# A change to a kernel

A Trainium2 kernel in raw Bass. Each change is traced through the code before it is run; then its result is given, and at the end why.

## The inputs

From the reference program:

~~~python
D_MODEL = 1024
BATCH = 1
SEQ = 256
DEPTH = 2
D_MIX = D_MODEL
DIFF_WIDTH = D_MIX // 2
DSA_WIDTH = D_MIX - DIFF_WIDTH
DIFF_HEADS = 4
DIFF_V_DIM = DIFF_WIDTH // DIFF_HEADS
DIFF_QK_DIM = DIFF_V_DIM // 2
DSA_HEADS = 4
DSA_HEAD_DIM = DSA_WIDTH // DSA_HEADS
IDX_HEADS = 8
IDX_DIM = 64
INDEX_TOPK = 256
ROPE_THETA = 500000.0
ROPE_FRACTION = 4
Q_BLOCK = 128
NORM_EPS = 1e-6
SUBLN_EPS = 1e-5
LN_EPS = 1e-6
SPLIT_SIZES = (
    DIFF_WIDTH, DIFF_WIDTH, DIFF_WIDTH, DIFF_WIDTH,
    DSA_WIDTH, DSA_WIDTH, DSA_WIDTH, DSA_WIDTH,
    IDX_HEADS * IDX_DIM, IDX_DIM, IDX_HEADS,
)
N_IN = sum(SPLIT_SIZES)
SPLIT_OFFSETS = [int(o) for o in np.cumsum(SPLIT_SIZES)[:-1]]
kernel_name = 'hybrid_diffattn_dsa_parallel_heads'
_drawn_inputs = setup_inputs
def setup_inputs(seed: int = 0) -> dict:
    key = jax.random.key(seed)
    ks = jax.random.split(key, 14)
    nrm = jax.random.normal
    f32 = jnp.float32
    return {
        'x': nrm(ks[0], (BATCH, SEQ, D_MODEL), f32),
        'positions': jnp.arange(SEQ, dtype=jnp.int32),
        'pre_norm_w': 1.0 + 0.02 * nrm(ks[1], (DEPTH, D_MODEL), f32),
        'post_norm_w': 1.0 + 0.02 * nrm(ks[2], (DEPTH, D_MODEL), f32),
        'w_in': nrm(ks[3], (DEPTH, D_MODEL, N_IN), f32) * D_MODEL ** -0.5,
        'w_out': nrm(ks[4], (DEPTH, D_MIX, D_MODEL), f32) * D_MIX ** -0.5,
        'lambda_q1': 0.1 * nrm(ks[5], (DEPTH, DIFF_QK_DIM), f32),
        'lambda_k1': 0.1 * nrm(ks[6], (DEPTH, DIFF_QK_DIM), f32),
        'lambda_q2': 0.1 * nrm(ks[7], (DEPTH, DIFF_QK_DIM), f32),
        'lambda_k2': 0.1 * nrm(ks[8], (DEPTH, DIFF_QK_DIM), f32),
        'diff_subln_w': 1.0 + 0.02 * nrm(ks[9], (DEPTH, DIFF_V_DIM), f32),
        'idx_k_norm_w': 1.0 + 0.02 * nrm(ks[10], (DEPTH, IDX_DIM), f32),
        'idx_k_norm_b': 0.02 * nrm(ks[11], (DEPTH, IDX_DIM), f32),
    }
def setup_inputs(seed=0):
    import zlib
    import numpy as np
    out = dict(_drawn_inputs(seed))
    spreads = {}
    factors = {}
    for name, (base, spread) in spreads.items():
        noise = np.random.default_rng([zlib.crc32(name.encode()), seed]).standard_normal(out[name].shape)
        drawn = base * np.exp(spread * noise) if base else spread * noise
        out[name] = __import__('jax').numpy.asarray(drawn.astype(out[name].dtype))
    for name, factor in factors.items():
        out[name] = (out[name] * factor).astype(out[name].dtype)
    return out
~~~

## The kernel

This version passes the check below. Parts that the changes do not touch are left out, as marked.

~~~python
from contextlib import ExitStack
import numpy as np
import concourse.bass as bass
from concourse import mybir
F32 = mybir.dt.float32
F32R = mybir.dt.float32r
I32 = mybir.dt.int32
ALU = mybir.AluOpType
ACT = mybir.ActivationFunctionType
AX = mybir.AxisListType
P = 128
DEPTH = 2
SEQ = 256
D_MODEL = 1024
WIDTH = 512
HEADS = 4
E = WIDTH // HEADS
DIFF_QK = E // 2
IDX_HEADS = 8
IDX_DIM = WIDTH // IDX_HEADS
N_IN = 9 * WIDTH + IDX_DIM + IDX_HEADS
TOPK = min(256, SEQ // 4)
ROPE_THETA = 500000.0
ROPE_FRACTION = 4
NORM_EPS, SUBLN_EPS, LN_EPS = 1e-6, 1e-5, 1e-6
BLOCKS = SEQ // P
KT = D_MODEL // P
FIRST_TILES = 2
WARM_UP = 10
HALF = KT // 2
PRE_N = DEPTH * KT + DEPTH
XT_N = PRE_N + KT * SEQ
NEG = -1e30
TAKEN = -3e38
TAKEN_ABOVE = -2e38
IQ, DG, TAIL, SG, DQ, DK, SQ, SK, DV, SV = range(10)
COLUMNS = [(8, WIDTH), (3, WIDTH), (9, IDX_DIM + IDX_HEADS), (7, WIDTH), (0, WIDTH), (1, WIDTH),
           (4, WIDTH), (5, WIDTH), (2, WIDTH), (6, WIDTH)]
CHUNKS = len(COLUMNS)
IN_UNITS = 2 * CHUNKS
UNITS = IN_UNITS + 4
GROUPS = BLOCKS * CHUNKS
RING = 4
assert UNITS % RING == 0
TAIL_GROUP, TAIL_BACK = BLOCKS * TAIL, BLOCKS * TAIL + 1
TAIL_N = COLUMNS[TAIL][1]
REST = [(c, b) for c in range(2, CHUNKS) for b in range(BLOCKS)]
def order(layer):
    return ([(0, 0), (0, 1), (1, 0), (1, 1)] if layer == 0 else [(0, 0), (1, 0), (0, 1), (1, 1)]) + REST
def place(layer, chunk, b):
    return order(layer).index((chunk, b))
HD = DIFF_QK // ROPE_FRACTION // 2
HS = E // ROPE_FRACTION // 2
NF = HD + HS
ROW = dict(lq1=DIFF_QK, lk1=DIFF_QK, lq2=DIFF_QK, lk2=DIFF_QK, ik_w=IDX_DIM, ik_b=IDX_DIM,
           post=D_MODEL, lam_init=1, one_minus=1)
AT = {}
for _name, _n in ROW.items():
    AT[_name] = (sum(ROW[x] for x in AT), sum(ROW[x] for x in AT) + _n)
ROW_N = sum(ROW.values())
T_IQ, T_IK, T_DQ, T_DK, T_SQ, T_PD0, T_PD1A = 4, 6, 7, 9, 11, 13, 14
T_SK, T_PD1B, T_MD0, T_PS0, T_MD1, T_PS1A, T_PS1B, T_MS0, T_MS1 = 15, 17, 18, 19, 20, 21, 22, 23, 24
T_USES = 25
S_IDX, S_DIFF0, S_DIFF1, S_DSA0, S_DSA1 = 0, 6, 8, 12, 13
S_USES = 15
class Count:
    def __init__(self, sem, per_layer, before=0):
        self.sem, self.per_layer, self.before = sem, per_layer, before
    def at(self, layer, n):
        return layer * self.per_layer + (self.before + n)
def build_trunk(nc, x, x_t, positions, freqs, rows, w_in, w_out, out):
    ctx = ExitStack()
    with ctx:
        def sb(name, shape, dt=F32):
            return ctx.enter_context(nc.sbuf_tensor(name, shape, dt))
        def pb(name, shape, dt=F32):
            return ctx.enter_context(nc.psum_tensor(name, shape, dt))
        def sem(name):
            return ctx.enter_context(nc.semaphore(name))
        def count(name, per_layer, before=0):
            return Count(sem(name), per_layer, before)
# ... lines 82 to 89 left out
        gate = sb("gate", [P, BLOCKS, 2, WIDTH])
        nat = sb("nat", [P, 2, BLOCKS, WIDTH])
        v_diff = sb("v_diff", [P, BLOCKS, WIDTH])
        v_dsa = sb("v_dsa", [P, BLOCKS, WIDTH])
# ... lines 94 to 102 left out
        pbuf = xt[:, PRE_N:XT_N].rearrange("p (a n) -> p a n", n=WIDTH)
        pT = sb("pT", [P, 3, WIDTH])
        mixn = sb("mixn", [P, 2, WIDTH])
        work = [sb("work0", [P, P]), sb("work1", [P, SEQ])]
        top8 = sb("top8", [P, 8])
# ... lines 108 to 130 left out
        A = [pb("bank_a0", [P, WIDTH]), pb("bank_a1", [P, WIDTH])]
        S = [pb("bank_s0", [P, WIDTH]), pb("bank_s1", [P, WIDTH])]
        T = [pb("bank_t0", [P, WIDTH]), pb("bank_t1", [P, WIDTH])]
        O = [pb("bank_o0", [P, WIDTH]), pb("bank_o1", [P, WIDTH])]
        Y = [[A[1], A[0]], S]
# ... lines 136 to 153 left out
        x_ready = count("x_ready", 2 * BLOCKS, -2 * BLOCKS)
# ... lines 155 to 163 left out
        x_squared = count("x_squared", 2)
# ... lines 165 to 167 left out
        ry_ready = count("ry_ready", 2)
# ... lines 169 to 186 left out
        dve_chain = count("dve_chain", DVE_STEPS)
        pool_setup = sem("pool_setup")
        def chunk_width(u):
            return COLUMNS[u // 2][1] if u < IN_UNITS else WIDTH
        def unit(ring, u):
            return ring[:, u % RING, :, 0:chunk_width(u)]
        def weights(layer, u):
            if u < IN_UNITS:
                part, width = COLUMNS[u // 2]
                k0, c0, w = u % 2 * HALF * P, part * WIDTH, w_in
            else:
                width = WIDTH
                k0, c0, w = (u - IN_UNITS) // 2 * HALF * P, (u - IN_UNITS) % 2 * WIDTH, w_out
            return w[layer, k0:k0 + HALF * P, c0:c0 + width].rearrange("(k p) n -> p k n", p=P)
        def param(name):
            a, b = AT[name]
            return prm[:, a:b]
        def bank_of(layer, g):
            if layer == 0 and g in (2, 3):
                return S[g - 2]
            return A[(g if g < TAIL_BACK else g - 1) % 2]
        pre = xt[:, 0:DEPTH * KT].rearrange("p (l k) -> p l k", l=DEPTH)
        subln_in = xt[:, DEPTH * KT:PRE_N]
        def x_at(b, k):
            return PRE_N + ((k // FIRST_TILES * BLOCKS + b) * FIRST_TILES + k % FIRST_TILES) * P
        def piece(ring, u, i):
            return ring[:, u, FIRST_TILES * i:FIRST_TILES * (i + 1), :]
        y_w = pbuf[:, :, :].rearrange("p (b a) n -> p b (a n)", b=BLOCKS)
        tail_t = pbuf[0:TAIL_N, 2, 0:SEQ]
        ik_tmp = pbuf[:, 1, 0:2 * BLOCKS * 2 * HD].rearrange("p (t b d) -> p t b d", t=2, b=BLOCKS)
# ... lines 217 to 220 left out
            def turned(i):
                sp.dma_start(xt[:, cuts[i]:cuts[i + 1]], x_t[:, cuts[i]:cuts[i + 1]]).then_inc(xt_landed[i], 16)
# ... lines 223 to 255 left out
        def _(pe):
            def turn_x(layer, b):
                for n in range(2):
                    pe.wait_ge(x_ready.sem, x_ready.at(layer, 2 * b + n + 1))
                    pe.wait_ge(t_drained.sem, t_drained.at(layer, 2 * b + n - 1))
                    for k in range(HALF):
                        at = (HALF * n + k) * P
                        mm = pe.transpose(T[n][:, k * P:(k + 1) * P], xres[:, b, at:at + P], ident[:, :])
                    mm.then_inc(t_filled.sem, 1)
            def body(layer):
                def bank_t(j):
                    if layer or j >= T_IQ + 2:
                        pe.wait_ge(t_drained.sem, t_drained.at(layer, j - 1))
                    return T[j % 2]
                def bank_s(j):
                    if j < 2:
                        pe.wait_ge(y_read.sem, y_read.at(layer, 0))
                    else:
                        pe.wait_ge(s_freed.sem, s_freed.at(layer, j - 1))
                    return S[j % 2]
                def turn(j, parts):
                    bank = bank_t(j)
                    for n, part in enumerate(parts):
                        mm = pe.transpose(bank[:, n * P:(n + 1) * P], part, ident[:, :])
                    mm.then_inc(t_filled.sem, 1)
                def turn_nat(j, slot, rope):
                    pe.wait_ge(rope_done.sem, rope_done.at(layer, rope))
                    for n in range(2):
                        turn(j + n, [nat[:, slot, b, f * P:(f + 1) * P] for f in (2 * n, 2 * n + 1) for b in range(BLOCKS)])
                def part_of(g, half):
                    chunk, b = order(layer)[g]
# ... lines 287 to 307 left out
                            def step(x, w, b, start=False, stop=False):
                                for kk in ks:
                                    mm = pe.matmul(A[b][:, :], x[:, HALF * half + kk, b * P:(b + 1) * P], w[:, half, kk, :],
                                                   start=start and kk == 0, stop=stop and kk == HALF - 1)
                                return mm
# ... lines 313 to 336 left out
                def first(g):
                    if layer == 0 and g < 4:
                        pass
                    elif g < 2:
                        pe.wait_ge(y_read.sem, y_read.at(layer, -1))
                    else:
                        pe.wait_ge(proj_moved.sem, proj_moved.at(layer, g - 2 if g == TAIL_BACK + 1 else g - 1))
                    mm = part_of(g, 0)
                    if order(layer)[g][1] == 1:
                        mm.then_inc(first_half_used.sem, 1)
                def second(g):
                    part_of(g, 1).then_inc(proj_done.sem, 1)
                def tail_products():
                    bank = bank_of(layer, TAIL_GROUP)[0:TAIL_N, 0:SEQ]
                    pe.wait_ge(proj_moved.sem, proj_moved.at(layer, TAIL_GROUP - 1))
                    for half in range(2):
                        u = 2 * TAIL + half
                        pe.wait_ge(lo_done.sem, lo_done.at(layer, u + 1))
                        for i, (w, x) in enumerate(((w_hi, h_hi), (w_hi, h_lo), (w_lo, h_hi))):
                            for kk in range(HALF):
                                mm = pe.matmul(bank, unit(w, u)[:, kk, :], x[:, HALF * half + kk, :],
                                               start=half == 0 and i == 0 and kk == 0,
                                               stop=half == 1 and i == 2 and kk == HALF - 1)
                        mm.then_inc((first_half_used if half == 0 else proj_done).sem, 1)
                def tail_back():
                    pe.wait_ge(proj_moved.sem, proj_moved.at(layer, TAIL_GROUP + 1))
                    for b in range(BLOCKS):
                        mm = pe.transpose(bank_of(layer, TAIL_BACK)[:, b * TAIL_N:(b + 1) * TAIL_N],
                                          tail_t[:, b * P:(b + 1) * P], ident[0:TAIL_N, 0:TAIL_N])
                    mm.then_inc(proj_done.sem, 1)
                def index_logits(j, b, pairs):
                    banks, n = (bank_s(j), bank_s(j + 1)), P * (b + 1)
                    for i, pair in enumerate(pairs):
                        for odd in range(2):
                            rows_h = slice(IDX_DIM * odd, IDX_DIM * (odd + 1))
                            mm = pe.matmul(banks[odd][:, i * n:(i + 1) * n], iqT[rows_h, pair, b * P:(b + 1) * P],
                                           ikT[rows_h, 0:n], start=True, stop=True)
                            if i == len(pairs) - 1:
                                mm.then_inc(s_filled.sem, 1)
                def diff_scores(j, b, heads):
                    banks, n = (bank_s(j), bank_s(j + 1)), P * (b + 1)
                    for i, h in enumerate(heads):
                        for m in range(2):
                            rows_m = slice(DIFF_QK * m, DIFF_QK * (m + 1))
                            mm = pe.matmul(banks[m][:, i * n:(i + 1) * n], dqT[rows_m, h, b * P:(b + 1) * P],
                                           dkT[rows_m, h, 0:n], start=True, stop=True)
                            if i == len(heads) - 1:
                                mm.then_inc(s_filled.sem, 1)
                def dsa_scores(j, b, heads):
                    bank, n = bank_s(j), P * (b + 1)
                    for i, h in enumerate(heads):
                        mm = pe.matmul(bank[:, i * n:(i + 1) * n], sqT[:, h, b * P:(b + 1) * P],
                                       skT[:, h, 0:n], start=True, stop=True)
                    mm.then_inc(s_filled.sem, 1)
                def turn_probs(j, use, b, heads):
                    n = P * (b + 1)
                    turn(j, [pbuf[:, use % 4, i * n + t * P:i * n + (t + 1) * P] for i in range(heads) for t in range(b + 1)])
                def values(o, b, v, tiles, drained, moved):
                    pe.wait_ge(t_drained.sem, t_drained.at(layer, drained))
                    pe.wait_ge(proj_moved.sem, proj_moved.at(layer, moved))
                    pe.wait_ge(mixn_ready.sem, mixn_ready.at(layer, o - 1))
                    for h, parts in enumerate(tiles):
                        for t, part in enumerate(parts):
                            mm = pe.matmul(O[o % 2][:, h * E:(h + 1) * E], part, v[:, t, h * E:(h + 1) * E],
                                           start=(t == 0), stop=(t == len(parts) - 1))
                    mm.then_inc(o_filled.sem, 1)
                def slot(i, n):
                    return pT[:, i, n * P:(n + 1) * P]
                def turn_mix(j, i, o):
                    pe.wait_ge(mixn_ready.sem, mixn_ready.at(layer, o + 1))
                    turn(j, [mixn[:, i, k * P:(k + 1) * P] for k in range(HALF)])
                def out_part(half, b, n):
                    x_hi, x_lo = (m_hi, m_lo) if half == 0 else (h_hi, h_lo)
                    u, tok = IN_UNITS + 2 * half + n, slice(b * P, (b + 1) * P)
                    bank = Y[b][n][:, :]
                    pe.wait_ge(lo_done.sem, lo_done.at(layer, u + 1))
                    for i, (x, w) in enumerate(((x_hi, w_hi), (x_lo, w_hi), (x_hi, w_lo))):
                        for kk in range(HALF):
                            mm = pe.matmul(bank, x[:, kk, tok], w[:, u % RING, kk, :], start=half == 0 and i == 0 and kk == 0,
                                           stop=half == 1 and i == 2 and kk == HALF - 1)
                    return mm
# ... lines 418 to 519 left out
        def _(act):
            def split_hi(layer, u):
                if u >= RING:
                    v = u - RING
                    if v % 2 == 0:
                        act.wait_ge(first_half_used.sem, first_half_used.at(layer, v // 2 + 1))
                    else:
                        last = TAIL_GROUP if v // 2 == TAIL else place(layer, v // 2, 1)
                        act.wait_ge(proj_done.sem, proj_done.at(layer, last + 1))
                act.wait_ge(raw_landed[u % RING].sem, raw_landed[u % RING].at(layer, 16 * (u // RING + 1)))
                act.activation(unit(w_hi, u), unit(raw, u), ACT.Copy).then_inc(hi_done.sem, 1)
            def x_hi(layer, b):
                for n in range(2):
                    j = 2 * b + n
                    act.wait_ge(t_drained.sem, t_drained.at(layer, j + 1))
                    act.activation(h_hi[:, HALF * n:HALF * (n + 1), b * P:(b + 1) * P],
                                   pT[:, j % 3, :].rearrange("p (k t) -> p k t", k=HALF), ACT.Copy).then_inc(h_hi_done.sem, 1)
            def square_x(layer, b):
                if layer:
                    act.wait_ge(x_ready.sem, x_ready.at(layer, 2 * b + 2))
                else:
                    act.wait_ge(x_landed[b], 16)
                act.activation(nat[:, b, :, :].rearrange("p a n -> p (a n)"), xres[:, b, :], ACT.Square,
                               accum_out=ms_x[:, b:b + 1]).then_inc(x_squared.sem, 1)
            def turned(b, q):
                for k in range(FIRST_TILES * q, FIRST_TILES * (q + 1)):
                    ins = act.activation(h_hi[:, k, b * P:(b + 1) * P], xt[:, x_at(b, k):x_at(b, k) + P], ACT.Copy, scale=pre[:, 0, k:k + 1])
                ins.then_inc(turned_hi, 1)
            def body(layer):
                def move(g):
# ... lines 550 to 561 left out
                    dst = {DG: gate[:, b, 0, :], SG: gate[:, b, 1, :], DV: v_diff[:, b, :],
                           SV: v_dsa[:, b, :], IQ: nat[:, 0, b, :], DQ: nat[:, 1, b, :], DK: nat[:, 0, b, :],
                           SQ: nat[:, 1, b, :], SK: nat[:, 0, b, :]}[chunk]
                    if g == place(layer, 0, b):
                        act.wait_ge(rx_ready.sem, rx_ready.at(layer, b + 1))
                    act.activation(dst, bank_of(layer, g)[:, 0:width], ACT.Silu if chunk in (DG, SG) else ACT.Copy,
                                   scale=rx[:, b:b + 1]).then_inc(proj_moved.sem, 1)
                def relu(j):
                    act.wait_ge(s_filled.sem, s_filled.at(layer, j + 1))
                    if j >= 4:
                        act.wait_ge(idx_used.sem, idx_used.at(layer, j - 3))
                    act.activation(pbuf[:, j % 4, :], S[j % 2][:, :], ACT.Relu).then_inc(s_freed.sem, 1)
                def exps(j, b, n_rows):
                    n, r = P * (b + 1), 4 * (j % 4)
                    act.wait_ge(s_freed.sem, s_freed.at(layer, j + 1))
                    for i in range(n_rows):
                        terms = pbuf[:, j % 4, i * n:(i + 1) * n]
                        ins = act.activation(terms, terms, ACT.Exp, scale=-1.0,
                                             bias=neg_max[:, r + i:r + i + 1], accum_out=sums[:, r + i:r + i + 1])
                    ins.then_inc(exps_done.sem, 1)
                def square_o(b):
                    act.wait_ge(o_filled.sem, o_filled.at(layer, b + 1))
                    for h in range(HEADS):
                        ins = act.activation(mixn[:, b, h * E:(h + 1) * E], O[b][:, h * E:(h + 1) * E], ACT.Square,
                                             accum_out=ms_o[:, HEADS * b + h:HEADS * b + h + 1])
                    ins.then_inc(o_squared.sem, 1)
                def square_y(b, n):
                    if (b, n) == (1, 0):
                        act.wait_ge(out_unit_used.sem, out_unit_used.at(layer, 3))
                    else:
                        act.wait_ge(y_done.sem, y_done.at(layer, b + 1))
                    act.activation(nat[:, b, n, :], Y[b][n][:, :], ACT.Square,
                                   accum_out=ep[:, 2 * b + n:2 * b + n + 1]).then_inc(y_squared.sem, 1)
                act.wait_ge(y_done.sem, y_done.at(layer, 0))
# ... lines 596 to 654 left out
                exps(13, 1, 2)
                exps(14, 1, 2)
                square_o(1)
                move(18)
                split_hi(layer, 22)
                move(19)
                split_hi(layer, 23)
                square_y(0, 0)
                square_y(0, 1)
                if layer < DEPTH - 1:
                    act.wait_ge(out_unit_used.sem, out_unit_used.at(layer, 1))
                    split_hi(layer + 1, 0)
                    act.wait_ge(out_unit_used.sem, out_unit_used.at(layer, 2))
                    split_hi(layer + 1, 1)
                    act.wait_ge(out_unit_used.sem, out_unit_used.at(layer, 3))
                    split_hi(layer + 1, 2)
                square_y(1, 0)
                if layer < DEPTH - 1:
                    x_hi(layer + 1, 0)
                square_y(1, 1)
                if layer < DEPTH - 1:
                    square_x(layer + 1, 0)
            act.wait_ge(neg_half_ready, 1)
            act.activation(spare, neg_half[:, 0:1], ACT.Sin)
            act.wait_ge(xt_landed[0], 16)
            turned(0, 0)
            act.wait_ge(xt_landed[1], 16)
            turned(1, 0)
            act.wait_ge(xt_landed[2], 16)
            turned(0, 1)
            act.wait_ge(raw_landed[0].sem, 16)
            act.activation(piece(w_hi, 0, 1), piece(raw, 0, 1), ACT.Copy).then_inc(hi_done.sem, 1)
            turned(1, 1)
            act.wait_ge(xt_landed[3], 16)
            turned(0, 2)
            act.wait_ge(piece_landed[1], 16)
            act.activation(piece(w_hi, 1, 0), piece(raw, 1, 0), ACT.Copy).then_inc(piece_hi[1], 1)
            turned(1, 2)
            act.wait_ge(xt_landed[4], 16)
            turned(0, 3)
            act.wait_ge(raw_landed[1].sem, 16)
            act.activation(piece(w_hi, 1, 1), piece(raw, 1, 1), ACT.Copy).then_inc(hi_done.sem, 1)
            turned(1, 3)
            split_hi(0, 2)
            for layer in range(DEPTH):
                body(layer)
        @block.vector
        def _(dve):
            steps = [0]
            def split_lo(layer, u):
                dve.wait_ge(hi_done.sem, hi_done.at(layer, u + 1))
                dve.tensor_tensor(unit(w_lo, u), unit(raw, u), unit(w_hi, u).bitcast(F32), ALU.subtract).then_inc(lo_done.sem, 1)
            def drain_x(layer, b):
                for n in range(2):
                    j = 2 * b + n
                    dve.wait_ge(t_filled.sem, t_filled.at(layer, j + 1))
                    if j == 3:
                        dve.wait_ge(h_lo_done.sem, h_lo_done.at(layer, 1))
                    w = pre[:, layer, HALF * n:HALF * (n + 1)][:, :, None].to_broadcast([P, HALF, P])
                    dve.tensor_tensor(pT[:, j % 3, :].rearrange("p (k t) -> p k t", k=HALF),
                                      T[j % 2][:, :].rearrange("p (k t) -> p k t", k=HALF), w, ALU.mult).then_inc(t_drained.sem, 1)
                for n in range(2):
                    j = 2 * b + n
                    dve.wait_ge(h_hi_done.sem, h_hi_done.at(layer, j + 1))
                    part = (slice(None), slice(HALF * n, HALF * (n + 1)), slice(b * P, (b + 1) * P))
                    dve.tensor_tensor(h_lo[part], pT[:, j % 3, :].rearrange("p (k t) -> p k t", k=HALF),
                                      h_hi[part].bitcast(F32), ALU.subtract).then_inc(h_lo_done.sem, 1)
            def body(layer):
                steps[0] = 0
                def mark(ins):
                    steps[0] += 1
                    ins.then_inc(dve_chain.sem, 1)
                def settle():
                    dve.wait_ge(dve_chain.sem, dve_chain.at(layer, steps[0]))
                def link(ins):
                    mark(ins)
                    settle()
                def drain(j, dst, scale=None):
                    dve.wait_ge(t_filled.sem, t_filled.at(layer, j + 1))
                    if scale is None:
                        ins = dve.tensor_copy(dst, T[j % 2][:, 0:dst.free_size()])
                    else:
                        ins = dve.tensor_scalar(dst, T[j % 2][:, :], scale, None, ALU.mult)
                    ins.then_inc(t_drained.sem, 1)
                def drain_pair(j, dst, scale=None):
                    for n in range(2):
                        drain(j + n, dst[:, 2 * n:2 * n + 2, :].rearrange("p f t -> p (f t)"), scale)
                def drain_mix(j, dst_hi, dst_lo, b, weight=None):
                    dve.wait_ge(t_filled.sem, t_filled.at(layer, j + 1))
                    part = (slice(None), slice(0, HALF), slice(b * P, (b + 1) * P))
                    src = T[j % 2][:, :].rearrange("p (k t) -> p k t", k=HALF)
                    if weight is None:
                        link(dve.tensor_copy(dst_hi[part], src))
                        ins = dve.tensor_tensor(dst_lo[part], src, dst_hi[part].bitcast(F32), ALU.subtract)
                    else:
                        link(dve.tensor_scalar(dst_hi[part], src, weight, None, ALU.mult))
                        ins = dve.scalar_tensor_tensor(out=dst_lo[part], in0=src, scalar=weight, in1=dst_hi[part].bitcast(F32),
                                                       op0=ALU.mult, op1=ALU.subtract)
                    ins.then_inc(t_drained.sem, 1)
                def index_key():
                    dve.wait_ge(proj_moved.sem, proj_moved.at(layer, place(layer, TAIL, 1) + 1))
                    for b in range(BLOCKS):
                        mark(dve.bn_stats(ik_st[:, 6 * b:6 * b + 6], ikn[:, b, 0:IDX_DIM]))
                    mark(dve.tensor_scalar(iw.rearrange("p (b h) -> p b h", b=BLOCKS), ikn[:, :, IDX_DIM:IDX_DIM + IDX_HEADS],
                                           IDX_HEADS ** -0.5 * IDX_DIM ** -0.5, None, ALU.mult))
                    settle()
                    for b in range(BLOCKS):
                        ins = dve.bn_aggr(ik_mv[:, 2 * b:2 * b + 2], ik_st[:, 6 * b:6 * b + 6])
                        if b == 0:
                            mark(ins)
                    ins.then_inc(ik_var.sem, 1)
                    dve.wait_ge(ik_rstd.sem, ik_rstd.at(layer, 1))
                    k = ik2[:, :, 0, :]
                    for b in range(BLOCKS):
                        mark(dve.tensor_scalar(ik2[:, b, 0, :], ikn[:, b, 0:IDX_DIM], ik_mv[:, 2 * b:2 * b + 1],
                                               ik_r[:, b:b + 1], ALU.subtract, ALU.mult))
                    settle()
                    wide = [P, BLOCKS, IDX_DIM]
                    link(dve.tensor_tensor(k, k, param("ik_w")[:, None, :].to_broadcast(wide), ALU.mult))
                    link(dve.tensor_tensor(k, k, param("ik_b")[:, None, :].to_broadcast(wide), ALU.add))
                    cos = tab[:, 0, :].rearrange("p (b h d) -> p b h d", b=BLOCKS, d=2 * HD)[:, :, 0, :]
                    sin = tab[:, 1, :].rearrange("p (b h d) -> p b h d", b=BLOCKS, d=2 * HD)[:, :, 0, :]
                    c = ik_tmp[:, 0]
                    s = ik_tmp[:, 1]
                    mark(dve.tensor_tensor(c, k[:, :, 0:2 * HD], cos, ALU.mult))
                    mark(dve.tensor_tensor(s[:, :, 0:HD], k[:, :, HD:2 * HD], sin[:, :, 0:HD], ALU.mult))
                    mark(dve.tensor_tensor(s[:, :, HD:2 * HD], k[:, :, 0:HD], sin[:, :, HD:2 * HD], ALU.mult))
                    settle()
                    link(dve.tensor_tensor(k[:, :, 0:2 * HD], c, s, ALU.add))
                    dve.tensor_copy(ik2[:, :, 1, :], k).then_inc(ik_ready.sem, 1)
                def index_sum(j, b, heads):
                    dve.wait_ge(s_freed.sem, s_freed.at(layer, j + 1))
                    n = P * (b + 1)
                    for i, h in enumerate(heads):
                        first = causal[:, P:SEQ] if b == 0 else causal[:, :]
                        ins = dve.scalar_tensor_tensor(out=work[b][:, :], in0=pbuf[:, j % 4, i * n:(i + 1) * n],
                                                       scalar=iw[:, IDX_HEADS * b + h:IDX_HEADS * b + h + 1],
                                                       in1=first if h == 0 else work[b][:, :], op0=ALU.mult, op1=ALU.add)
                        if i < len(heads) - 1:
                            link(ins)
                    ins.then_inc(idx_used.sem, 1)
                    dve.wait_ge(idx_used.sem, idx_used.at(layer, j + 1))
                def choose(b, rounds):
                    for _ in range(rounds):
                        link(dve.max(top8[:, :], work[b][:, :]))
                        link(dve.match_replace(work[b][:, :], top8[:, :], work[b][:, :], TAKEN))
                def mask_unchosen(b):
                    link(dve.tensor_scalar(work[b][:, :], work[b][:, :], TAKEN_ABOVE, NEG, ALU.is_gt, ALU.mult))
                    if b == 0:
                        link(dve.tensor_tensor(work[b][:, :], work[b][:, :], causal[:, P:SEQ], ALU.min))
                def mask_scores(j, b, n_rows, mask):
                    dve.wait_ge(s_filled.sem, s_filled.at(layer, j + 1))
                    if j in (10, 11):
                        dve.wait_ge(t_filled.sem, t_filled.at(layer, T_PD0 + 1))
                    n, r = P * (b + 1), 4 * (j % 4)
                    for i in range(n_rows):
                        ins = dve.tensor_tensor_reduce(pbuf[:, j % 4, i * n:(i + 1) * n], S[j % 2][:, i * n:(i + 1) * n], mask,
                                                       -1.0, -TAKEN, ALU.add, ALU.min, neg_max[:, r + i:r + i + 1])
                    ins.then_inc(s_freed.sem, 1)
                def combine(j, b, n_heads, kept_at):
                    n, r = P * (b + 1), 4 * (j % 4)
                    dve.wait_ge(exps_done.sem, exps_done.at(layer, j + 2 - S_DIFF0))
                    first, second = sums[:, r:r + n_heads], sums[:, r + 4:r + 4 + n_heads]
                    ratio, kept = inv[:, r + 4:r + 4 + n_heads], sum_sq[:, HEADS * b + kept_at:HEADS * b + kept_at + n_heads]
                    mark(dve.scalar_tensor_tensor(out=kept, in0=first, scalar=E * SUBLN_EPS, in1=first, op0=ALU.mult, op1=ALU.mult))
                    link(dve.reciprocal(ratio, second))
                    link(dve.scalar_tensor_tensor(out=ratio, in0=ratio, scalar=neg_lam, in1=first, op0=ALU.mult, op1=ALU.mult))
                    for i in range(n_heads):
                        p0 = pbuf[:, j % 4, i * n:(i + 1) * n]
                        p1 = pbuf[:, j % 4 + 1, i * n:(i + 1) * n]
                        ins = dve.scalar_tensor_tensor(out=p0, in0=p1, scalar=inv[:, r + 4 + i:r + 5 + i], in1=p0, op0=ALU.mult, op1=ALU.add)
                        if i < n_heads - 1:
                            mark(ins)
                    ins.then_inc(combined.sem, 1)
                def gated(o, scalars):
                    b, mixer = o % 2, o // 2
                    for h in range(HEADS):
                        part = slice(h * E, (h + 1) * E)
                        ins = dve.scalar_tensor_tensor(out=mixn[:, b, part], in0=O[b][:, part], scalar=scalars[h],
                                                       in1=gate[:, b, mixer, part], op0=ALU.mult, op1=ALU.mult)
                    ins.then_inc(mixn_ready.sem, 1)
                def gate_diff(b):
                    dve.wait_ge(ro_ready.sem, ro_ready.at(layer, b + 1))
                    gated(b, [ro[:, HEADS * b + h:HEADS * b + h + 1] for h in range(HEADS)])
                def gate_dsa(b):
                    for use in ((12,), (13, 14))[b]:
                        r, n = 4 * (use % 4), 4 if b == 0 else 2
                        mark(dve.reciprocal(inv[:, r:r + n], sums[:, r:r + n]))
                    settle()
                    dve.wait_ge(o_filled.sem, o_filled.at(layer, 3 + b))
                    gated(2 + b, [inv[:, (h if b == 0 else 4 * (1 + h // 2) + h % 2):][:, 0:1] for h in range(HEADS)])
                def weight_y(b):
                    for n in range(2):
                        dve.wait_ge(y_squared.sem, y_squared.at(layer, 2 * b + n + 1))
                        part = slice(n * WIDTH, (n + 1) * WIDTH)
                        ins = dve.tensor_tensor(y_w[:, b, part], Y[b][n][:, :], param("post")[:, part], ALU.mult)
                    ins.then_inc(y_read.sem, 1)
                def residual(b):
                    dve.wait_ge(y_read.sem, y_read.at(layer, b + 1))
                    dve.wait_ge(ry_ready.sem, ry_ready.at(layer, b + 1))
                    link(dve.transpose(pT[:, 0, :], mixn[:, 0, :]))
                    for n in range(2):
                        part = slice(n * WIDTH, (n + 1) * WIDTH)
                        dve.scalar_tensor_tensor(out=xres[:, b, part], in0=y_w[:, b, part], scalar=ry[:, b:b + 1],
                                                 in1=xres[:, b, part], op0=ALU.mult, op1=ALU.add).then_inc(x_ready.sem, 1)
                split_lo(layer, 3)
                if layer:
                    drain_x(layer, 1)
                split_lo(layer, 4)
                dve.wait_ge(prm_landed.sem, prm_landed.at(layer, 16))
                lam_a, lam_b = pbuf[:, 0, 0:DIFF_QK], pbuf[:, 0, DIFF_QK:2 * DIFF_QK]
                mark(dve.tensor_tensor_reduce(lam_a, param("lq1"), param("lk1"), 1.0, 0.0, ALU.mult, ALU.add, lam_s[:, 0:1]))
                dve.tensor_tensor_reduce(lam_b, param("lq2"), param("lk2"), 1.0, 0.0, ALU.mult, ALU.add, lam_s[:, 1:2]).then_inc(lam_summed.sem, 1)
                split_lo(layer, 5)
                split_lo(layer, 6)
                split_lo(layer, 7)
                split_lo(layer, 8)
                index_key()
                drain_pair(T_IQ, iqT)
                split_lo(layer, 9)
                drain(T_IK, ikT[:, :])
                split_lo(layer, 10)
                split_lo(layer, 11)
                if layer == 0:
                    dve.wait_ge(causal_ready, 1)
                index_sum(0, 0, (0, 2, 4, 6))
                index_sum(1, 0, (1, 3, 5, 7))
                index_sum(2, 1, (0, 2))
                index_sum(3, 1, (1, 3))
                split_lo(layer, 12)
                index_sum(4, 1, (4, 6))
                index_sum(5, 1, (5, 7))
                choose(0, 4)
                split_lo(layer, 13)
                choose(0, 4)
                mask_unchosen(0)
                drain_pair(T_DQ, dqT, DIFF_QK ** -0.5)
                split_lo(layer, 14)
                choose(1, 3)
                drain_pair(T_DK, dkT)
                split_lo(layer, 15)
                mask_scores(6, 0, 4, causal[:, P:SEQ])
                mask_scores(7, 0, 4, causal[:, P:SEQ])
                choose(1, 2)
                dve.wait_ge(lam_exped.sem, lam_exped.at(layer, 1))
                link(dve.tensor_tensor(neg_lam, lam_e[:, 1:2], lam_e[:, 0:1], ALU.subtract))
                link(dve.tensor_tensor(neg_lam, neg_lam, param("lam_init"), ALU.subtract))
                combine(6, 0, HEADS, 0)
                mask_scores(8, 1, 2, causal[:, :])
                mask_scores(9, 1, 2, causal[:, :])
                split_lo(layer, 16)
                drain_pair(T_SQ, sqT, E ** -0.5)
                combine(8, 1, 2, 0)
                drain(T_PD0, pT[:, 0, :])
                mask_scores(10, 1, 2, causal[:, :])
                mask_scores(11, 1, 2, causal[:, :])
                choose(1, 3)
                mask_unchosen(1)
                drain(T_PD1A, pT[:, 1, :])
                split_lo(layer, 17)
                combine(10, 1, 2, 2)
                drain_pair(T_SK, skT)
                split_lo(layer, 18)
                drain(T_PD1B, pT[:, 2, :])
                mask_scores(12, 0, 4, work[0][:, :])
                split_lo(layer, 19)
                split_lo(layer, 20)
                gate_diff(0)
                split_lo(layer, 21)
                mask_scores(13, 1, 2, work[1][:, :])
                mask_scores(14, 1, 2, work[1][:, :])
                dve.wait_ge(subln_ready.sem, subln_ready.at(layer, 1))
                drain_mix(T_MD0, m_hi, m_lo, 0, subln)
                gate_diff(1)
                drain(T_PS0, pT[:, 0, :])
                split_lo(layer, 22)
                drain_mix(T_MD1, m_hi, m_lo, 1, subln)
                drain(T_PS1A, pT[:, 1, :])
                gate_dsa(0)
                drain(T_PS1B, pT[:, 2, :])
                drain_mix(T_MS0, h_hi, h_lo, 0)
                split_lo(layer, 23)
                gate_dsa(1)
                weight_y(0)
                residual(0)
                drain_mix(T_MS1, h_hi, h_lo, 1)
                if layer < DEPTH - 1:
                    split_lo(layer + 1, 0)
                    split_lo(layer + 1, 1)
                    drain_x(layer + 1, 0)
                weight_y(1)
                if layer < DEPTH - 1:
                    split_lo(layer + 1, 2)
                residual(1)
                assert steps[0] == DVE_STEPS, steps[0]
            dve.nop().then_inc(out_unit_used.sem, out_unit_used.before)
            dve.nop().then_inc(y_done.sem, y_done.before)
            dve.nop().then_inc(y_read.sem, y_read.before)
            dve.nop().then_inc(mixn_ready.sem, mixn_ready.before)
            def low_turned(b, q):
                dve.wait_ge(turned_hi, 2 * q + b + 1)
                tok = slice(b * P, (b + 1) * P)
                for k in range(FIRST_TILES * q, FIRST_TILES * (q + 1)):
                    ins = dve.scalar_tensor_tensor(out=h_lo[:, k, tok], in0=xt[:, x_at(b, k):x_at(b, k) + P], scalar=pre[:, 0, k:k + 1],
                                                   in1=h_hi[:, k, tok].bitcast(F32), op0=ALU.mult, op1=ALU.subtract)
                ins.then_inc(turned_lo, 1)
            def low_piece(u, i):
                return dve.tensor_tensor(piece(w_lo, u, i), piece(raw, u, i), piece(w_hi, u, i).bitcast(F32), ALU.subtract)
            low_turned(0, 0)
            dve.wait_ge(piece_landed[0], 16)
            dve.tensor_copy(piece(w_hi, 0, 0), piece(raw, 0, 0)).then_inc(piece_hi[0], 1)
            dve.wait_ge(piece_hi[0], 1)
            low_piece(0, 0).then_inc(piece_lo[0], 1)
            low_turned(1, 0)
            low_turned(0, 1)
            dve.wait_ge(hi_done.sem, 1)
            low_piece(0, 1).then_inc(lo_done.sem, 1)
            low_turned(1, 1)
            low_turned(0, 2)
            dve.wait_ge(piece_hi[1], 1)
            low_piece(1, 0).then_inc(piece_lo[1], 1)
            low_turned(1, 2)
            low_turned(0, 3)
            dve.wait_ge(hi_done.sem, 2)
            low_piece(1, 1).then_inc(lo_done.sem, 1)
            low_turned(1, 3)
            split_lo(0, 2)
            for layer in range(DEPTH):
                body(layer)
        @block.gpsimd
        def _(pool):
            steps, setup = [0], [0]
            def root_x(layer, b):
                pool.wait_ge(x_squared.sem, x_squared.at(layer, b + 1))
                mean = ep[:, 4 + b:5 + b]
                pool.tensor_scalar(mean, ms_x[:, b:b + 1], 1.0 / D_MODEL, NORM_EPS, ALU.mult, ALU.add).then_inc(mean_ready.sem, 1)
                pool.wait_ge(mean_ready.sem, mean_ready.at(layer, b + 1))
                pool.tensor_tensor(rx[:, b:b + 1], mean, neg_half[:, 0:1], ALU.pow).then_inc(rx_ready.sem, 1)
            def settle_setup(ins):
                setup[0] += 1
                ins.then_inc(pool_setup, 1)
                pool.wait_ge(pool_setup, setup[0])
            def rotary_tables():
                pool.wait_ge(trig_ready, 1)
                for t, heads, half, at in ((0, IDX_HEADS, HD, 0), (2, HEADS, HS, HD)):
                    sin, cos = (trig[:, 4 + i, :].rearrange("p (b f) -> p b f", b=BLOCKS)[:, :, None, at:at + half]
                                .to_broadcast([P, BLOCKS, heads, half]) for i in range(2))
                    c, s = (tab[:, t + i, :].rearrange("p (b h d) -> p b h d", b=BLOCKS, h=heads) for i in range(2))
                    for part in range(2):
                        to = slice(part * half, (part + 1) * half)
                        settle_setup(pool.tensor_copy(c[:, :, :, to], cos))
                        settle_setup(pool.tensor_scalar(s[:, :, :, to], sin, (-1.0, 1.0)[part], None, ALU.mult))
            def rotary_angles():
                turn_parts = (6.28125, 0.0019350051879882812, 3.019916e-07)
                pi, magic = 3.1415925, 1.5 * 2.0 ** 23
                ang, whole, arg, product = trig[:, 0, :], trig[:, 1, :], trig[:, 2:4, :], trig[:, 6, :]
                pool.wait_ge(small_landed, 32)
                settle_setup(pool.tensor_copy(pos_f[:, :], pos_i[:, :]))
                for b in range(BLOCKS):
                    settle_setup(pool.tensor_scalar(ang[:, b * NF:(b + 1) * NF], frq[:, :], pos_f[:, b:b + 1], None, ALU.mult))
                settle_setup(pool.tensor_scalar(whole, ang, 1.0 / (2.0 * np.pi), magic, ALU.mult, ALU.add))
                settle_setup(pool.tensor_scalar(whole, whole, -magic, None, ALU.add))
                for part in turn_parts:
                    settle_setup(pool.tensor_scalar(product, whole, -part, None, ALU.mult))
                    settle_setup(pool.tensor_tensor(ang, ang, product, ALU.add))
                settle_setup(pool.tensor_copy(arg[:, 0, :], ang))
                settle_setup(pool.tensor_scalar(arg[:, 1, :], ang, 0.5 * np.pi, None, ALU.add))
                settle_setup(pool.tensor_scalar(whole, arg[:, 1, :], pi, -2.0 * np.pi, ALU.is_gt, ALU.mult))
                settle_setup(pool.tensor_tensor(arg[:, 1, :], arg[:, 1, :], whole, ALU.add))
                pool.tensor_scalar(arg, arg, pi, -pi, ALU.min, ALU.max).then_inc(angles_ready, 1)
            def body(layer):
                steps[0] = 0
                def link(ins):
                    steps[0] += 1
                    ins.then_inc(pool_chain.sem, 1)
                    pool.wait_ge(pool_chain.sem, pool_chain.at(layer, steps[0]))
                def inverse_root(dst, src, floor, tmp, signal):
                    link(pool.tensor_tensor(tmp, src, floor, ALU.add))
                    pool.tensor_tensor(dst, tmp, neg_half[:, 0:dst.free_size()], ALU.pow).then_inc(signal.sem, 1)
                def rope(chunk, heads, half, table):
                    pool.wait_ge(proj_moved.sem, proj_moved.at(layer, place(layer, chunk, 1) + 1))
                    order = (IQ, DQ, DK, SQ, SK).index(chunk)
                    slot = order % 2
                    if order:
                        pool.wait_ge(rope_done.sem, rope_done.at(layer, order))
                    v = nat[:, slot, :, :].rearrange("p b (h d) -> p (b h) d", h=heads)
                    cos, sin, c, s = (a.rearrange("p (g d) -> p g d", d=2 * half)
                                      for a in (tab[:, table, :], tab[:, table + 1, :], rt[:, 0, :], rt[:, 1, :]))
                    link(pool.tensor_tensor(c, v[:, :, 0:2 * half], cos, ALU.mult))
                    link(pool.tensor_tensor(s[:, :, 0:half], v[:, :, half:2 * half], sin[:, :, 0:half], ALU.mult))
                    link(pool.tensor_tensor(s[:, :, half:2 * half], v[:, :, 0:half], sin[:, :, half:2 * half], ALU.mult))
                    pool.tensor_tensor(v[:, :, 0:2 * half], c, s, ALU.add).then_inc(rope_done.sem, 1)
                if layer:
                    root_x(layer, 1)
                else:
                    rotary_tables()
                rope(IQ, IDX_HEADS, HD, 0)
                pool.wait_ge(prm_landed.sem, prm_landed.at(layer, 16))
                pool.tensor_scalar(subln, subln_in[:, layer:layer + 1], param("one_minus"), E ** 0.5, ALU.mult, ALU.mult).then_inc(subln_ready.sem, 1)
                pool.wait_ge(ik_var.sem, ik_var.at(layer, 1))
                link(pool.tensor_scalar(ik_e, ik_mv[:, 1:4:2], LN_EPS, None, ALU.add))
                pool.tensor_tensor(ik_r, ik_e, neg_half[:, 0:2], ALU.pow).then_inc(ik_rstd.sem, 1)
                rope(DQ, 2 * HEADS, HD, 0)
# ... lines 1058 to 1065 left out
                for b in range(BLOCKS):
                    part, mean = ep[:, 2 * b:2 * b + 1], ep[:, 6 + b:7 + b]
                    pool.wait_ge(y_squared.sem, y_squared.at(layer, 2 * b + 1))
                    link(pool.tensor_scalar(part, part, 1.0 / D_MODEL, NORM_EPS, ALU.mult, ALU.add))
                    pool.wait_ge(y_squared.sem, y_squared.at(layer, 2 * b + 2))
                    link(pool.tensor_scalar(mean, ep[:, 2 * b + 1:2 * b + 2], 1.0 / D_MODEL, part, ALU.mult, ALU.add))
                    pool.tensor_tensor(ry[:, b:b + 1], mean, neg_half[:, 0:1], ALU.pow).then_inc(ry_ready.sem, 1)
                if layer < DEPTH - 1:
# ... lines 1074 to 1087 left out
DVE_STEPS = 83
POOL_STEPS = 22
def kernel(x, positions, pre_norm_w, post_norm_w, w_in, w_out, lambda_q1, lambda_k1, lambda_q2, lambda_k2,
# ... lines 1091 to 1108 left out
    args = [nc.dram_tensor(f"in_{name}", a.shape, mybir.dt.from_np(a.dtype), kind="ExternalInput").ap() for name, a in arrays.items()]
    result = nc.dram_tensor("out", (1, SEQ, D_MODEL), F32, kind="ExternalOutput").ap()
# ... lines 1111 to 1114 left out
~~~

## The check

Each version is built for the chip and then run in the instruction-level simulator with its race detector on. The run must end, and the outputs must be finite and agree with the reference within bounds. A version can fail by a data race, a semaphore race, a deadlock, NaN or inf, wrong values, a read of memory that it has not written, or a refusal by the build. The simulator fills memory that was never written with NaN and refuses most reads of bytes that still belong to an earlier tile. The race detector takes semaphore waits and drains, with what follows from them, as order. Queue order serves between TensorE's matmuls and transposes, except in the row-tile case below; on another engine it does not order a compute instruction's write after an earlier compute instruction's read, whatever the distance. It also counts as data races, when nothing orders them, two engines on one PSUM bank and 32-partition quadrant, reads included; two matmuls from different row tiles of one tiling mode into one bank and quadrant; and two Pool instructions in which different Q7 cores both read or both write the same 16 partitions, the cores being counted from each operand's start partition. A wait on an engine's compute instruction covers its earlier compute instructions. Most reads of SBUF or PSUM bytes last written under another tensor's name are refused, padding included.

## Change 1, to the kernel above

~~~diff
--- before.py
+++ after.py
@@ -852,7 +852,7 @@
                 def residual(b):
                     dve.wait_ge(y_read.sem, y_read.at(layer, b + 1))
                     dve.wait_ge(ry_ready.sem, ry_ready.at(layer, b + 1))
-                    link(dve.transpose(pT[:, 0, :], mixn[:, 0, :]))
+                    link(dve.transpose(nat[:, 0, :, :].rearrange("p b n -> p (b n)"), y_w[:, b, :]))
                     for n in range(2):
                         part = slice(n * WIDTH, (n + 1) * WIDTH)
                         dve.scalar_tensor_tensor(out=xres[:, b, part], in0=y_w[:, b, part], scalar=ry[:, b:b + 1],
~~~

### Trace

1. The diff has one hunk, in `residual(b)` on the Vector queue. The linked transpose now writes `nat[:, 0, :, :].rearrange("p b n -> p (b n)")`, slot 0 with both block rows, 2 x 512 = 1024 fp32 columns on 128 partitions. It reads `y_w[:, b, :]`, 1024 columns of the `pbuf` view. It used to write `pT[:, 0, :]` from `mixn[:, 0, :]`, 512 columns. The semaphore is still `dve_chain`, one step per call. No PSUM bank is touched.

2. Shapes: `nat` is `[P, BLOCKS=2 slots, 2, 512]` in effect, so slot 0 flattens to [128, 1024]. `pbuf` covers KT*SEQ = 2048 columns as 4 rows of 512, so `y_w` is [128, 2, 1024] and `y_w[:, b, :]` is [128, 1024]. The shapes match. Both dimensions are multiples of 32, as the 32x32 blocks of the Vector transpose need, and both operands are in SBUF from partition 0. Still one `link` per call, two calls per layer, so `steps[0] == DVE_STEPS` at 83 is unchanged.

3. Is `y_w[:, b, :]` written before the read? `weight_y(b)` writes both halves, and the second carries `.then_inc(y_read.sem, 1)`. `residual` opens with `dve.wait_ge(y_read.sem, y_read.at(layer, b + 1))`, and a wait on that instruction covers the earlier half. The later `scalar_tensor_tensor` only reads `y_w` too. The read closes.

4. Who uses the result, and who else touches slot 0? No printed line reads the transposed bytes, so values suffer only if another user of slot 0 is overrun. Printed users near the layer's end include: PE's `turn_nat` of SK; ACT's `square_y(0, n)`, writing `nat[:, 0, n, :]`; ACT's `square_x(layer + 1, 0)`, writing `nat[:, 0, :, :]`; and the next layer's IQ `move`, writing `nat[:, 0, b, :]`.

5. First trip, layer 0, b = 0. `drain_pair(T_SK, skT)` has earlier waited on `t_filled`, so PE's reads of SK are over. `weight_y(0)` waits for `y_squared` 1 and 2, so both `square_y(0, n)` writes are over. `square_y(1, n)` goes to slot 1. Against `square_x(1, 0)`: it waits for `x_ready.at(1, 2)` = 4 + (-4 + 2) = 2. The two increments come from `residual(0)`, after `link` has waited for the transpose. The b = 0 call is ordered on both sides.

6. Second trip, layer 0, b = 1. The target is slot 0 again, since the index is fixed at 0 and does not follow b. ACT ends its layer 0 body with `square_y(1, 0)`, `x_hi(1, 0)`, `square_y(1, 1)`, `square_x(1, 0)`. The last needs only `x_ready` at 2, met by `residual(0)`; `residual(1)` raises it to 3 and 4. So nothing makes ACT wait for the second transpose.

7. Does the Vector queue wait for `square_x(1, 0)` instead? Before `residual(1)`, `drain_x(1, 0)` waits for `t_filled` and `h_hi_done`, the latter from `x_hi(1, 0)`, ahead of `square_x` on ACT. `split_lo(1, 2)` waits for `hi_done` from `split_hi(1, 2)`, also ahead. `weight_y(1)` waits for `y_squared` up to 4, from `square_y(1, 1)`, which directly precedes `square_x`. None reaches it.

8. Could `ry_ready` carry the order? Pool's loop for b = 1 waits for `y_squared` 3 and 4, then increments `ry_ready`. The `x_squared` wait sits in `root_x`; the printed loop has none, and the branch `if layer < DEPTH - 1:` stands after the loop, its content left out. `ry_ready` at 2 therefore says nothing about `square_x`. `y_read` is incremented by the Vector queue itself.

9. The result: `square_x(1, 0)` on ACT and the transpose of `residual(1)` on Vector both write all of `nat[:, 0, :, :]`, both set free once `square_y(1, 1)` is done, with no wait in either direction. The Trainium skill's overview says engines run in parallel and meet only through semaphores, and that unsynchronised access to one memory is a real hazard. ACT issues the square right after `square_y(1, 1)`, and Vector does `weight_y(1)` and `split_lo(1, 2)` and then waits for Pool.

10. Remaining places: in layer 1 no `square_x` follows, so its second transpose meets no such writer. Layer 1's IQ `move` is a further later writer of slot 0; its full waits are partly left out in `move` and `part_of`, and the finding does not need it. The dropped `pT` and `mixn` accesses took no waits with them.

11. Weighing: operands, counts and the b = 0 call hold. The b = 1 call in layer 0 leaves two writes on different engines to the same SBUF bytes with nothing ordering them, on every schedule. Both outputs are scratch there, so values need not be wrong first; the race detector should report a data race.

Verdict before the run: it fails with a data race (chance of passing: 4 in 100).

### Result

The version failed with a data race.

~~~text
RaceCondition: Single-core race (core 0)
WRITE(nat) without proper synchronization with prior op WRITE(nat) which is Activation instruction #115, but this WRITE is only synchronized with Activation instructions through #114.
Prior Instruction I-2258 : ACT Activation wait:S[x_ready]>=2 out=[dt.float32@nat_set:[[2048, 128], [1, 1024]], dt.float32@st_set+8:[[160, 128], [1, 1]]] in=[dt.float32@xres_set:[[2048, 128], [1, 1024]], 0, 1, 0] func=ActivationFunctionType.Square  update:S[x_squared]++1
Current Instruction I-2828 : DVE StreamTranspose wait:S[ry_ready]>=2 out=[dt.float32@nat_set:[[2048, 128], [1, 1024]]] in=[dt.float32@xt_pbuf_set+1042:[[2066, 128], [1, 1024]]]  update:S[dve_chain]++1
~~~

## Trying a fix

Steps 6 and 9 found it. Activation #115, I-2258, is `square_x(1, 0)` under `x_ready` >= 2; Vector's I-2828 is the transpose of `residual(1)` under `ry_ready` >= 2, ordered only through #114. The scratch slot must follow `b`, so `x_ready` orders slot 1 too.

~~~diff
--- before.py
+++ after.py
@@ -853,5 +853,5 @@
                     dve.wait_ge(y_read.sem, y_read.at(layer, b + 1))
                     dve.wait_ge(ry_ready.sem, ry_ready.at(layer, b + 1))
-                    link(dve.transpose(nat[:, 0, :, :].rearrange("p b n -> p (b n)"), y_w[:, b, :]))
+                    link(dve.transpose(nat[:, b, :, :].rearrange("p b n -> p (b n)"), y_w[:, b, :]))
                     for n in range(2):
                         part = slice(n * WIDTH, (n + 1) * WIDTH)
~~~

For b = 1 the target is slot 1. `weight_y(1)` waits for both `square_y(1, n)` writes there, and `drain_pair(T_SQ, ...)` followed PE's reads. `square_x(1, 1)` waits for `x_ready` 4, raised after the linked transpose. The b = 0 call is unchanged, and no count or space moves. The remaining risk is a slot 1 user in left-out lines, which looks small. Chance of passing: 95 in 100.

The patched version passed the check.

The run confirms the cure in the simulator, not on a chip. The transpose still reads `y_w`, and no wait is added; only the fixed slot 0 is given up. "The scratch slot must follow `b`" is too strong for the reported pair: with slot 0 kept, a wait in `residual(1)` of layer 0 for `x_squared` at 2 + 1 = 3 would order those two writes. Whether that alone would pass rests on left-out lines, since layer 1's IQ `move` also writes slot 0. Where `square_x(1, 1)` is called is left out; the forecast left such lines open.

## Why change 1 failed

The rule, from the check, is that two writes to the same bytes on different engines need a semaphore wait between them, even where nobody reads the result. Before the change the linked transpose wrote `pT`, so no printed Vector line wrote `nat`.

For a chip the case is unclear (not run). The hazard is real by the overview, but no printed line reads either result from slot 0, and `ms_x` leaves by `accum_out`. Whether a late transpose could reach layer 1's IQ `move` hangs on lines left out.

The trace in hindsight. The forecast of a data race was right. Steps 6 to 8 decided it, and the patched version bears them out: with slot 1 for b = 1 the race is gone. One phrase is false: step 9's "both set free once `square_y(1, 1)` is done". The transpose also needs `y_read` from `weight_y(1)` and `ry_ready` at 2 from Pool, as that step's own last sentence says. The sizes, the 83 steps and the `x_ready` sums hold on recount. Step 2 puts the name `BLOCKS` on the slot axis of `nat`; the code has `[P, 2, BLOCKS, WIDTH]`, and the sizes are the same. Step 8 leaves Pool's lines after the loop unread, and the failing run settles that `ry_ready` brings no order. Step 10 leaves the IQ `move` open; neither run settles it.

To carry over. When a repeated helper gets a fixed scratch slot that another engine also writes, check every call separately: a wait that orders the first call may already be satisfied before the second.
